# A change to a kernel

A Trainium2 kernel in raw Bass. Each change is traced through the code before it is run; then its result is given, and at the end why.

## The inputs

From the reference program:

~~~python
D_MODEL = 1024
BATCH = 1
SEQ = 512
DEPTH = 2
DEC_BATCH = 8
DEC_SEQ = 1
PAST_LEN = 4096
PAGE_SIZE = 128
N_EVEN = (DEPTH + 1) // 2
N_ODD = DEPTH // 2
GLA_HEADS = 4
GLA_DK = D_MODEL // 16
GLA_DV = D_MODEL // 8
GLA_K_WIDTH = GLA_HEADS * GLA_DK
GLA_V_WIDTH = GLA_HEADS * GLA_DV
GATE_RANK = 16
GATE_NORMALIZER = 16.0
POOL_WINDOWS = (2, 4, 8, 16)
POOL_GROUPS = len(POOL_WINDOWS)
POOL_WIDTH = D_MODEL // 2
POOL_GROUP_WIDTH = POOL_WIDTH // POOL_GROUPS
POOL_BUF = max(POOL_WINDOWS) - 1
EVEN_IN = 2 * GLA_K_WIDTH + 2 * GLA_V_WIDTH + GATE_RANK + POOL_WIDTH
RET_HEADS = 4
RET_DK = D_MODEL // RET_HEADS
RET_DV = 2 * RET_DK
RET_QK_WIDTH = RET_HEADS * RET_DK
RET_V_WIDTH = RET_HEADS * RET_DV
ODD_IN = 2 * RET_QK_WIDTH + 2 * RET_V_WIDTH
ROPE_BASE = 10000.0
D_FF = -(-8 * D_MODEL // (3 * 256)) * 256
CHUNK = 64
EPS = 1e-6
kernel_name = "hybrid_gla_pool_retnet_step"
_drawn_inputs = setup_inputs
def setup_inputs(seed: int = 0) -> dict:
    key = jax.random.key(seed)
    ks = jax.random.split(key, 24)
    f32 = jnp.float32
    def nrm(k, shape, scale):
        return jax.random.normal(k, shape, f32) * scale
    return {
        "x_prompt": nrm(ks[0], (BATCH, SEQ, D_MODEL), 1.0),
        "x_sample": nrm(ks[1], (DEC_BATCH, DEC_SEQ, D_MODEL), 1.0),
        "state_gla": nrm(ks[2], (N_EVEN, DEC_BATCH, GLA_HEADS, GLA_DK, GLA_DV), 0.5),
        "state_pool": nrm(ks[3], (N_EVEN, DEC_BATCH, POOL_BUF, POOL_WIDTH), 1.0),
        "state_ret": nrm(ks[4], (N_ODD, DEC_BATCH, RET_HEADS, RET_DK, RET_DV), 1.0),
        "norm_mix": 1.0 + nrm(ks[5], (DEPTH, D_MODEL), 0.02),
        "norm_ffn": 1.0 + nrm(ks[6], (DEPTH, D_MODEL), 0.02),
        "norm_final": 1.0 + nrm(ks[7], (D_MODEL,), 0.02),
        "w_in_even": nrm(ks[8], (N_EVEN, D_MODEL, EVEN_IN), D_MODEL ** -0.5),
        "w_gate_b": nrm(ks[9], (N_EVEN, GATE_RANK, GLA_K_WIDTH), GATE_RANK ** -0.5),
        "b_gate": nrm(ks[10], (N_EVEN, GLA_K_WIDTH), 0.1),
        "gla_gain": 1.0 + nrm(ks[11], (N_EVEN, GLA_DV), 0.02),
        "pool_w": nrm(ks[12], (N_EVEN, POOL_GROUPS, POOL_GROUP_WIDTH, POOL_GROUP_WIDTH),
                       POOL_GROUP_WIDTH ** -0.5),
        "pool_scale": 1.0 + nrm(ks[13], (N_EVEN, POOL_WIDTH), 0.02),
        "w_out_even": nrm(ks[14], (N_EVEN, GLA_V_WIDTH + POOL_WIDTH, D_MODEL),
                          (GLA_V_WIDTH + POOL_WIDTH) ** -0.5),
        "w_in_odd": nrm(ks[15], (N_ODD, D_MODEL, ODD_IN), D_MODEL ** -0.5),
        "w_out_odd": nrm(ks[16], (N_ODD, RET_V_WIDTH, D_MODEL), RET_V_WIDTH ** -0.5),
        "w_ffn_gate": nrm(ks[17], (DEPTH, D_MODEL, D_FF), D_MODEL ** -0.5),
        "w_ffn_up": nrm(ks[18], (DEPTH, D_MODEL, D_FF), D_MODEL ** -0.5),
        "w_ffn_down": nrm(ks[19], (DEPTH, D_FF, D_MODEL), D_FF ** -0.5),
    }
def setup_inputs(seed=0):
    import zlib
    import numpy as np
    out = dict(_drawn_inputs(seed))
    spreads = {}
    factors = {'norm_ffn': 2.875, 'norm_final': 2.864, 'gla_gain': 5.311, 'pool_scale': 3.709}
    for name, (base, spread) in spreads.items():
        noise = np.random.default_rng([zlib.crc32(name.encode()), seed]).standard_normal(out[name].shape)
        drawn = base * np.exp(spread * noise) if base else spread * noise
        out[name] = __import__('jax').numpy.asarray(drawn.astype(out[name].dtype))
    for name, factor in factors.items():
        out[name] = (out[name] * factor).astype(out[name].dtype)
    return out
~~~

## The kernel

This version passes the check below. Parts that the changes do not touch are left out, as marked.

~~~python
from contextlib import ExitStack
import numpy as np
import concourse.bass as bass
from concourse import mybir
F32 = mybir.dt.float32
F32R = mybir.dt.float32r
ACT = mybir.ActivationFunctionType
ALU = mybir.AluOpType
ds = bass.ds
P = 128
DM, KT = 1024, 8
NP_, NS, T = 512, 8, 520
HT = T // 2
BLK = NP_ // P
# ... lines 15 to 18 left out
HEADS = 4
# ... lines 20 to 36 left out
M_OI = M_D[0] + 8
# ... lines 38 to 43 left out
V_GAIN, V_GLA, V_PS, V_BG, V_KS, V_GM, V_N = 0, 40, 41, 45, 47, 63, 67
def build(nc, io):
# ... lines 46 to 53 left out
    whi = [fixed(f"whi{i}", [P, W_FULL], F32R) for i in range(2)]
    wlo = [fixed(f"wlo{i}", [P, W_FULL], F32R) for i in range(2)]
    x = fixed("x", [P, KT, T], F32)
    h = [fixed("h_hi", [P, KT, T], F32R), fixed("h_lo", [P, KT, T], F32R)]
# ... lines 58 to 63 stand in the diff
    vec = fixed("vec", [P, V_N], F32)
    eps = fixed("eps", [P, 8], F32)
    rt = fixed("rt", [P, 20], F32)
    rr = fixed("rr", [P, 20], F32)
# ... lines 68 to 103 left out
    o32, oh = region("o32", [P, 16, T], F32, 0)
# ... lines 105 to 109 left out
    PROB_OFF = o
# ... lines 111 to 117 left out
    sring, o = region("sring", [P, 4, 2, 512], F32, o)
    vs, o = region("vs", [64, 512], F32R, o)
    ks, o = region("ks", [P, 2, NS], F32, o)
    qs, o = region("qs", [P, 2, NS], F32, o)
    vsel, o = region("vsel", [P, NS], F32R, o)
    osel, o = region("osel", [P, P + NS], F32R, o)
    TAIL = 5632
    assert TAIL >= 1280 * 4 and TAIL + 2048 <= 4 * TB
    th, _ = region("th", [P, 512], F32R, PROB_OFF + TAIL)
    tl = at("tl", [P, 512], F32R, offset=RS_OFF)
    with ExitStack() as ctx:
        def sem(name):
            return ctx.enter_context(nc.semaphore(name))
        ps = [ctx.enter_context(nc.psum_tensor(f"ps{i}", [P, 2, 512], F32)) for i in range(2)]
        ax = [ctx.enter_context(nc.psum_tensor(f"ax{i}", [P, 512], F32)) for i in range(4)]
# ... lines 133 to 142 left out
        s_ms, s_rt, s_rr, s_bc, s_rstd = (sem("mean_square"), sem("rms"), sem("rms_inverted"),
# ... lines 144 to 164 left out
        r_pv, r_pvc, r_st, r_stc, r_sto = [sem(n) for n in (
# ... lines 166 to 171 left out
        r_vl, r_sel, r_ta, r_qs, r_th, r_tl, r_osr, r_ot, r_rc = [sem(n) for n in (
            "ret_dec_v_lo", "ret_selectors", "ret_dec_q0", "ret_dec_qsum", "ret_dec_sum_hi", "ret_dec_sum_lo",
            "ret_dec_o_rows", "ret_dec_o_turned", "ret_rstd_copied")]
        r_sq, r_acc, r_ms, r_rt, r_rr, r_bc = [sem(n) for n in (
            "ret_o_squared", "ret_squares", "ret_ms", "ret_rms", "ret_rms_inverted", "ret_rstd_spread")]
        r_sg, r_on, r_gd = sem("ret_silu"), sem("ret_normed"), sem("ret_gated")
# ... lines 178 to 183 left out
        def flat(t, i):
            return t[:, ds(i, 1), :].rearrange("p a n -> p (a n)")
# ... lines 186 to 196 left out
        def _(sp):
            def load(c, slot, src, idx, n):
# ... lines 199 to 201 left out
                sp.dma_start(raw[slot][:, 0:n],
                             src[ds(idx, 1)].rearrange("a p n -> p (a n)")).then_inc(s_raw[slot], 16)
# ... lines 204 to 213 left out
            for dst, name, s in ((ones, "ones", s_ones), (ident, "ident", s_id), (reset, "reset", s_reset),
                                 (wgb, "wgb", s_wgb), (gs, "gs", s_gsl), (poolw, "poolw", s_poolw),
                                 (pbuf, "pbuf", s_pbuf), (invc, "invc", s_invc)):
                sp.dma_start(dst[:], io[name]).then_inc(s, 16)
# ... lines 218 to 234 left out
            sp.wait_ge(r_sto, 16 * HEADS)
            for q in range(4):
                sp.wait_ge(r_so[q], 16 * HEADS * NS // 4)
        @block.scalar
        def _(act):
            def hi(c, slot, size, used):
# ... lines 241 to 243 left out
                act.activation(whi[slot][:, 0:size], raw[slot][:, 0:size], ACT.Copy).then_inc(s_whi, 1)
            def settled():
                act.sem_inc(s_astep, 1)
            def h_hi(n, m, ready):
                act.wait_ge(*ready)
                settled()
                act.activation(flat(h[0], m), flat(x, m), ACT.Copy, scale=gain(n, m)).then_inc(s_hhi, 1)
            def root(n):
# ... lines 252 to 254 left out
                act.activation(rstd[:, 0:NP_], ax[2][:], ACT.Copy)
                act.activation(rstd[:, NP_:T], ax[3][:, 72:72 + NS], ACT.Copy).then_inc(s_rstd, 1)
            act.wait_ge(s_wa, 16)
            act.activation(wa_hi[:], wa_raw[:], ACT.Copy).then_inc(s_wah, 1)
# ... lines 259 to 272 left out
            act.activation(et[:], et[:], ACT.Exp, scale=-1.0).then_inc(s_sp, 1)
# ... lines 274 to 277 left out
            act.activation(eb[:], et[:], ACT.Exp, scale=1.0 / 16).then_inc(s_eb, 1)
            act.activation(ex[:], et[:], ACT.Exp, scale=-1.0 / 16).then_inc(s_enb, 1)
            act.wait_ge(s_dl, 2)
            act.activation(ex[:, :, 0:NP_], ex[:, :, 0:NP_], ACT.Exp, scale=1.0 / 16).then_inc(s_edl, 1)
            e_hi(3)
            for b in range(BLK):
                act.wait_ge(s_vt, b + 1)
                act.activation(evtok[:, b, :], ax[b][:], ACT.Copy).then_inc(s_vtc, 1)
# ... lines 286 to 289 left out
            def pool_hi(q):
                act.wait_ge(s_mm, E_AT[f"p{q}"] + 1)
                act.activation(halves(op_hi, 4 + q), mt(E_AT[f"p{q}"]), ACT.Copy,
                               scale=vec[:, V_PS + q:V_PS + q + 1]).then_inc(s_ophi, 1)
            for q in range(4):
                act.wait_ge(s_at, q + 1)
                act.activation(att[:, q].rearrange("p b n -> p (b n)"), ax[q][:], ACT.Copy).then_inc(s_atc, 1)
            for q in range(2):
                act.wait_ge(s_kt, q + 1)
                act.activation(kdtok[:, 2 * q:2 * q + 2, :].rearrange("p b n -> p (b n)"), ax[q][:],
                               ACT.Copy).then_inc(s_ktc, 1)
# ... lines 301 to 303 left out
            act.activation(evs[:], ax[2][0:NS, :], ACT.Copy).then_inc(s_ktc, 1)
            pool_hi(1)
            e_hi(5)
            for name in E_ORDER[E_AT["g0"]:]:
# ... lines 308 to 311 left out
                if name == AFTER_O:
                    for k in range(HEADS):
                        act.wait_ge(s_o, k + 1)
                        act.activation(ev[:, k, 0:NP_], ax[k][:], ACT.Copy).then_inc(s_oc, 1)
                if name == AFTER_OD:
                    act.wait_ge(s_od, 1)
                    for r in range(2):
                        a = act.activation(ev[:, r:4:2, NP_:T], ax[r][:, 0:16].rearrange("p (i b) -> p i b", i=2), ACT.Copy)
# ... lines 320 to 322 left out
            act.activation(rt[:], ax[3][:, 64:84], ACT.Sqrt, bias=eps[:, 0:1], scale=8.0).then_inc(s_ort, 1)
            for q in range(HEADS):
                act.wait_ge(s_og, q + 1)
                act.activation(op_hi[:, q, :], tmp[q][:], ACT.Copy).then_inc(s_ophi, 1)
# ... lines 327 to 330 left out
            def ffn(l):
                c0, m0, d0, dm = C_F[l], M_F[l], C_D[l], M_D[l]
                nrm = 1 + 2 * l
                def pair(i, size, first=False):
                    for j in range(2):
                        n = 2 * i + j
                        g = FT * l + n
                        if first and j == 0:
# ... lines 339 to 341 left out
                        act.activation(t1[:], t0[:], ACT.Silu).then_inc(s_sg, 1)
# ... lines 343 to 345 left out
                        act.activation(flat(hid_hi, n), t3[:], ACT.Copy).then_inc(s_hidhi, 1)
                pair(0, W_FULL, first=True)
# ... lines 348 to 360 left out
            ffn(0)
            act.wait_ge(s_mm, M_OI)
            act.activation(vsel[:], ones[:, 8:16], ACT.Copy).then_inc(r_sel, 1)
            act.wait_ge(s_out, M_OI)
# ... lines 365 to 373 stand in the diff
                               ACT.Copy).then_inc(r_osc, 1)
            def finish_root(hp):
                act.wait_ge(r_ms, hp + 1)
                act.activation(rt[:, 0:5], ax[3][:, 64:69], ACT.Sqrt, bias=eps[:, 0:1], scale=2.0).then_inc(r_rt, 1)
            def finish_copy(hp):
                act.wait_ge(r_bc, hp + 1)
                act.activation(rs[:, 0:NP_], ax[2][:], ACT.Copy)
                act.activation(rs[:, NP_:T], ax[3][:, 72:72 + NS], ACT.Copy).then_inc(r_rc, 1)
            def decay(hh, b):
                n = 8 * hh + b
                act.wait_ge(r_in[b % 4], 16 * (2 * hh + b // 4 + 1))
                settled()
                act.activation(sring[:, b % 4].rearrange("p t n -> p (t n)"), sring[:, b % 4].rearrange("p t n -> p (t n)"),
# ... lines 387 to 397 stand in the diff
                def chunk(n):
                    hi(C_OI + 6 * hh + n + 2, n % 2, W_FULL, (s_mm, m0 + 2 * n + 2))
# ... lines 400 to 419 stand in the diff
                    act.wait_ge(r_z, 1)
                act.activation(vs[0:NS, :], ax[3][0:NS, :], ACT.Copy).then_inc(r_trc, 1)
                decay(hh, 0)
                decay(hh, 1)
                def silu(q):
                    act.wait_ge(s_out, m0 + 8 + q + 1)
                    if not first:
                        act.wait_ge(r_gd, 4 * hh)
                    act.activation(rg[:, q, :], tmp[q][:], ACT.Silu).then_inc(r_sg, 1)
# ... lines 429 to 439 stand in the diff
                    settled()
                    for b in range(2):
# ... lines 442 to 452 stand in the diff
                    settled()
                    act.activation(o32[:, ds(4 * hh + q, 1), 0:NP_].rearrange("p a n -> p (a n)"), ax[q % 2][:],
                                   ACT.Copy).then_inc(r_pvc, 1)
                def state(q):
# ... lines 457 to 495 stand in the diff
                out_hi(12 + q)
            with act.Fori(0, N_OO // 2) as i:
                for j in range(2):
# ... lines 499 to 504 left out
        def _(dve):
            def lo(c, slot, size):
                dve.wait_ge(s_whi, c + 1)
                dve.tensor_tensor(wlo[slot][:, 0:size], raw[slot][:, 0:size], whi[slot][:, 0:size].bitcast(F32),
                                  ALU.subtract).then_inc(s_wlo, 1)
            def h_lo(n, m):
                dve.wait_ge(s_hhi, 8 * n + m + 1)
                dve.scalar_tensor_tensor(out=flat(h[1], m), in0=flat(x, m), scalar=gain(n, m),
                                         in1=flat(h[0], m).bitcast(F32), op0=ALU.mult,
                                         op1=ALU.subtract).then_inc(s_hlo, 1)
# ... lines 515 to 517 left out
            def taken(m, par, out, other=None, op=ALU.mult):
# ... lines 519 to 521 left out
            dve.tensor_tensor(wa_lo[:], wa_raw[:], wa_hi[:].bitcast(F32), ALU.subtract).then_inc(s_wal, 1)
# ... lines 523 to 533 left out
            def z_tile(i):
                m = E_AT[f"z{i}"]
                dve.wait_ge(s_mm, m + 1)
                dve.tensor_scalar(halves(ex, i), mt(m), vec[:, V_BG + i:V_BG + i + 1], None, ALU.add).then_inc(s_out, 1)
# ... lines 538 to 541 left out
            for t in range(2):
                a = dve.tensor_tensor(a16[:, HT * t:HT * t + HT], ax[t][0:16, 0:HT], rstd[0:16, HT * t:HT * t + HT], ALU.mult)
# ... lines 544 to 554 left out
            dve.scalar_tensor_tensor(out=eb[:], in0=ex[:], scalar=0.0, in1=et[:], op0=ALU.min,
                                     op1=ALU.subtract).then_inc(s_la, 1)
            dve.wait_ge(s_la, 1)
            dve.wait_ge(s_reset, 16)
            for i in range(2):
                dve.tensor_tensor_scan(et[:, i, 0:NP_], reset[:], eb[:, i, 0:NP_], 0.0, ALU.mult, ALU.add).then_inc(s_b, 1)
# ... lines 561 to 564 left out
            dve.scalar_tensor_tensor(out=eq[:, :, 0:NP_], in0=eq[:, :, 0:NP_], scalar=0.125, in1=eb[:, :, 0:NP_],
                                     op0=ALU.mult, op1=ALU.mult).then_inc(s_qe, 1)
            dve.tensor_scalar(eq[:, :, NP_:T], eq[:, :, NP_:T], 0.125, None, ALU.mult).then_inc(s_qe, 1)
# ... lines 568 to 570 left out
            dve.tensor_tensor(ke[:, :, 0:NP_], ek[:, :, 0:NP_], ex[:, :, 0:NP_], ALU.mult).then_inc(s_ke, 1)
            dve.wait_ge(s_ke, 1)
            for i in range(2):
                dve.tensor_tensor(ex[:, i, 0:NP_].rearrange("p (c n) -> p c n", n=CH),
                                  et[:, i, CH - 1:NP_:CH].unsqueeze(2).to_broadcast([P, NCH, CH]),
                                  et[:, i, 0:NP_].rearrange("p (c n) -> p c n", n=CH), ALU.subtract).then_inc(s_dl, 1)
            e_take("v2", halves(ev, 2))
            dve.wait_ge(s_edl, 1)
            dve.tensor_tensor(ek[:, :, 0:NP_], ek[:, :, 0:NP_], ex[:, :, 0:NP_], ALU.mult).then_inc(s_kd, 1)
            dve.wait_ge(s_gsl, 16)
            dve.wait_ge(s_qe, 4)
            dve.tensor_tensor(gs[:].rearrange("p i b n -> p (i b) n"), gs[:].rearrange("p i b n -> p (i b) n"),
                              eas[:].rearrange("p i b -> p (i b)").unsqueeze(2).to_broadcast([P, 2 * NS, P]),
                              ALU.mult).then_inc(s_gsd, 1)
# ... lines 585 to 591 left out
            def pool_group(g):
                u, wdw = tmp[g % 2], 2 << g
                pooled = (rs, acc)[g % 2]
# ... lines 595 to 604 left out
                for lv in range(g + 1):
                    d, nxt = 1 << lv, (t2, t3)[lv % 2]
# ... lines 607 to 615 left out
                dve.scalar_tensor_tensor(out=pooled[:, NP_:T], in0=cur[:, 16:24], scalar=1.0 / wdw, in1=u[:, NP_:T],
                                         op0=ALU.mult, op1=ALU.subtract).then_inc(s_pm, 1)
# ... lines 618 to 636 left out
            for b in range(NS):
                dve.wait_ge(s_vb, b // 2 + 1)
                for i in range(2):
                    dve.scalar_tensor_tensor(out=gs[:, i, b, :],
                                             in0=ax[b // 2][:, 256 * (b % 2) + 128 * i:256 * (b % 2) + 128 * i + 128],
                                             scalar=ek[:, i, NP_ + b:NP_ + b + 1], in1=gs[:, i, b, :], op0=ALU.mult,
                                             op1=ALU.add).then_inc(s_dn, 1)
# ... lines 644 to 647 left out
            for c in range(NCH):
                for i in range(2):
# ... lines 650 to 652 left out
                    else:
                        dve.wait_ge(s_st, n - 1)
                        dve.scalar_tensor_tensor(out=states[:, i, c, :], in0=states[:, i, c - 1, :],
                                                 scalar=elast[:, i, c:c + 1], in1=u, op0=ALU.mult,
                                                 op1=ALU.add).then_inc(s_st, 1)
# ... lines 658 to 667 left out
            for q in range(HEADS):
                dve.wait_ge(s_obc, q + 1)
                dve.scalar_tensor_tensor(out=ev[:, q, 0:NP_], in0=ev[:, q, 0:NP_], scalar=vec[:, V_GLA:V_GLA + 1],
                                         in1=ax[q % 3][:], op0=ALU.mult, op1=ALU.mult)
                dve.scalar_tensor_tensor(out=ev[:, q, NP_:T], in0=ev[:, q, NP_:T], scalar=vec[:, V_GLA:V_GLA + 1],
                                         in1=ax[3][:, 96 + 8 * q:104 + 8 * q], op0=ALU.mult, op1=ALU.mult).then_inc(s_on, 1)
                dve.wait_ge(s_on, q + 1)
                dve.wait_ge(s_gs, q + 1)
                dve.tensor_tensor(tmp[q][:], ev[:, q, :], gsil[:, q, :], ALU.mult).then_inc(s_og, 1)
                dve.wait_ge(s_ophi, 5 + q)
                dve.tensor_tensor(op_lo[:, q, :], tmp[q][:], op_hi[:, q, :].bitcast(F32), ALU.subtract).then_inc(s_oplo, 1)
            def residual(m, par, row):
                taken(m, par, halves(x, row), halves(x, row), ALU.add)
# ... lines 681 to 686 left out
            def ffn(l):
                c0, m0, d0, dm = C_F[l], M_F[l], C_D[l], M_D[l]
                def pair(i, size, first=False):
                    for j in range(2):
                        n = 2 * i + j
                        g = FT * l + n
                        if first and j == 0:
# ... lines 694 to 697 left out
                            else:
                                for q in range(4):
                                    dve.wait_ge(r_so[q], 16 * HEADS * NS // 4)
                        want(dve, s_sg, g)
                        taken(m0 + 2 * n, m0 % 2, two(t0))
                        taken(m0 + 2 * n + 1, (m0 + 1) % 2, two(t2))
# ... lines 704 to 706 left out
                        dve.tensor_tensor(t3[:], t2[:], t1[:], ALU.mult).then_inc(s_hid, 1)
                        lo(c0 + n + 2, j, size)
                        dve.wait_ge(s_hidhi, g + 1)
                        dve.tensor_tensor(flat(hid_lo, n), t3[:], flat(hid_hi, n).bitcast(F32),
                                          ALU.subtract).then_inc(s_hidlo, 1)
                pair(0, W_FULL, first=True)
# ... lines 713 to 729 left out
            def finish_invert(hp):
                dve.wait_ge(r_rt, hp + 1)
                dve.reciprocal(rr[:, 0:5], rt[:, 0:5]).then_inc(r_rr, 1)
            def finish_gate(hp, q):
                o = flat(o32, 4 * hp + q)
                dve.wait_ge(r_rc, hp + 1)
                dve.wait_ge(r_sg, 4 * hp + q + 1)
                dve.tensor_tensor(o, o, rs[:], ALU.mult).then_inc(r_on, 1)
                dve.wait_ge(r_on, 4 * hp + q + 1)
                dve.tensor_tensor(o, o, flat(rg, q), ALU.mult).then_inc(r_gd, 1)
            def new_state(hh, b):
                dve.wait_ge(r_vb, 8 * hh + b + 1)
                dve.wait_ge(r_g, 8 * hh + b + 1)
                dve.wait_ge(r_ks, hh + 1)
                for t in range(2):
                    a = dve.scalar_tensor_tensor(out=sring[:, b % 4, t, :], in0=ax[2][:], scalar=ks[:, t, b:b + 1],
                                                 in1=sring[:, b % 4, t, :], op0=ALU.mult, op1=ALU.add)
# ... lines 747 to 758 stand in the diff
                def chunk(n):
                    lo(C_OI + 6 * hh + n + 2, n % 2, W_FULL)
                if first:
# ... lines 762 to 764 left out
                    for i in range(2):
                        dve.tensor_tensor(cs[:, i, :], cs[:, i, :], rstd[:], ALU.mult).then_inc(r_csr, 1)
                for t in range(4):
                    if t == 2 and not first:
# ... lines 769 to 781 stand in the diff
                    for u in range(2):
                        dve.wait_ge(s_mm, m0 + t + u + 1)
                        src = ps[(M_OI + t + u) % 2][:, :, 0:HT]
                        dve.tensor_tensor(two(tmp[u]), src, halves(cs, 0), ALU.mult)
                        dve.tensor_tensor(two(tmp[2 + u]), src, halves(cs, 1), ALU.mult).then_inc(s_out, 1)
                    dve.wait_ge(s_out, m0 + t + 2)
                    dve.tensor_tensor(dst[:, 0, :], t0[:], t3[:], ALU.subtract).then_inc(r_rot, 1)
                    dve.tensor_tensor(dst[:, 1, :], t1[:], t2[:], ALU.add).then_inc(r_rot, 1)
                rope(4, rq, 0)
# ... lines 791 to 797 stand in the diff
                dve.tensor_copy(qs[:], rq[:, :, NP_:T])
                dve.tensor_scalar(ks[:], rk[:, :, NP_:T], 1.0 / 16, None, ALU.mult).then_inc(r_ks, 1)
                dve.wait_ge(r_trc, 7 * hh + 5)
                dve.wait_ge(r_z, 1)
                dve.tensor_tensor(vs[32:32 + NS, :], ax[3][0:NS, :], vs[0:NS, :].bitcast(F32), ALU.subtract).then_inc(r_vl, 1)
                if not first:
# ... lines 804 to 807 left out
                def probs(j):
# ... lines 809 to 812 left out
                    dve.tensor_tensor(prob[:, at_:at_ + n], ax[j % 2][:, 0:n], dec[:, 0:n], ALU.mult).then_inc(r_p, 1)
                g_tile(0)
                probs(0)
# ... lines 816 to 851 stand in the diff
                out_lo(n)
            with dve.Fori(0, N_OO // 2) as i:
                for j in range(2):
# ... lines 855 to 861 left out
            for m in range(KT):
                dve.scalar_tensor_tensor(out=x[:, m, :], in0=x[:, m, :], scalar=gain(4, m), in1=rstd[:], op0=ALU.mult,
                                         op1=ALU.mult).then_inc(s_y, 1)
        @block.gpsimd
        def _(pool):
            pool.memset(eps[:], EPS).then_inc(s_eps, 1)
            def squares(n, m, ready):
                pool.wait_ge(*ready)
                if m == 0:
                    if n:
                        pool.wait_ge(s_ms, n)
                    pool.tensor_tensor(acc[:], x[:, m, :], x[:, m, :], ALU.mult).then_inc(s_acc, 1)
                else:
                    pool.wait_ge(s_acc, 8 * n + m)
                    pool.tensor_tensor(sq[:], x[:, m, :], x[:, m, :], ALU.mult).then_inc(s_sq, 1)
                    pool.wait_ge(s_sq, 7 * n + m)
                    pool.tensor_tensor(acc[:], acc[:], sq[:], ALU.add).then_inc(s_acc, 1)
            for m in range(KT):
                squares(0, m, (s_x[m // 2], 16))
            for q in range(HEADS):
# ... lines 882 to 893 left out
            for q in range(HEADS):
# ... lines 895 to 898 left out
                pool.tensor_tensor((sq, acc)[q % 2][:], ev[:, q, :], ev[:, q, :], ALU.mult).then_inc(s_osq, 1)
            pool.wait_ge(s_oms, 4)
            for n, m0 in ((1, M_EO), (2, M_D[0])):
                for m in range(KT):
                    squares(n, m, (s_out, m0 + m + 1))
# ... lines 904 to 924 stand in the diff
                    pool.dma_start(io["ret_s"][ds(4 * b + hh, 1)].rearrange("a p n -> p (a n)"),
                                   sring[:, b % 4, :, :].rearrange("p t n -> p (t n)")).then_inc(r_so[b % 4], 16)
                    if b + 3 < NS or not last:
                        if b or not first:
                            pool.wait_ge(r_so[(b + 3) % 4], 16 * (2 * hh + (b + 3) // 4))
                            pool.wait_ge(r_qs, 8 * hh + b)
                            pool.sem_inc(s_pstep, 1)
                        dec_load(hh + (b + 3) // NS, (b + 3) % NS)
                    if b == 1 and not last:
# ... lines 934 to 939 stand in the diff
                               rst[:].rearrange("p t n -> p (t n)")).then_inc(r_sto, 16)
            pool.wait_ge(s_mm, M_OI)
            pool.memset(vs[:].bitcast(F32), 0.0).then_inc(r_z, 1)
            pool.dma_start(dec[:], io["dec"][0]).then_inc(r_d, 16)
            for b in range(3):
                dec_load(0, b)
            pool.wait_ge(s_ms, 3)
            head(0)
# ... lines 948 to 954 stand in the diff
                    squares(n, m, (s_out, m0 + m + 1))
        @block.tensor
        def _(pe):
            def product(m, par, ks_, lhs, rhs, first, last, before=None, after=None, count=True, banks=None):
                dst = banks or [ps[par][:, t, 0:HT] for t in range(2)]
                if first and not (isinstance(m, int) and m == 2):
                    want(pe, s_out, m - 1)
                for n, (kw, kx) in enumerate(ks_):
                    if before:
                        before(kx)
                    for q, (a, b) in enumerate(((0, 0), (0, 1), (1, 0))):
                        for t in range(2):
                            ins = pe.matmul(dst[t], lhs(a, kw), rhs[b][:, kx, HT * t:HT * t + HT],
                                            start=(first and n == 0 and q == 0), stop=(last and n == len(ks_) - 1 and q == 2))
                    if after:
                        after(n)
                if count:
                    ins.then_inc(s_mm if last else s_half, 1)
# ... lines 973 to 977 left out
            def mean_square(src, col, sem_):
                for i, (a, _, _) in enumerate(BLOCKS):
                    ins = pe.matmul(ax[3][:, col + i:col + i + 1], src[:, a:a + P], ones[:, 0:1], start=True, stop=True)
                ins.then_inc(sem_, 1)
            def spread_blocks(bank, col, rcol, blocks):
                for i in blocks:
                    a, c, n = BLOCKS[i]
                    dst = ax[bank][:, a:a + P] if i < BLK else ax[3][:, col:col + NS]
                    ins = pe.matmul(dst, rr[:, rcol + i:rcol + i + 1].to_broadcast([P, P]), ident[:, c:c + n],
# ... lines 987 to 990 left out
            def norm_sum(n):
# ... lines 992 to 995 left out
                mean_square(acc, 64, s_ms)
# ... lines 997 to 1004 left out
            def e_tile(name):
# ... lines 1006 to 1018 left out
                elif name[0] == "p":
# ... lines 1020 to 1024 left out
                    src = (rs, acc)[g % 2]
                    for t in range(2):
                        ins = pe.matmul(ps[m % 2][:, t, 0:HT], poolw[:, g, :], src[:, HT * t:HT * t + HT],
# ... lines 1028 to 1035 left out
            def gla_turn_v():
                for b in range(BLK):
# ... lines 1038 to 1040 left out
                    for q in range(4):
                        ins = pe.transpose(ax[b][:, P * q:P * q + P], ev[:, q, P * b:P * b + P], ident[:])
                    ins.then_inc(s_vt, 1)
            def gla_att():
                pe.wait_ge(s_qe, 2)
                pe.wait_ge(s_ke, 1)
                for q in range(HEADS):
# ... lines 1048 to 1053 left out
            def gla_turn_k():
                pe.wait_ge(s_kd, 1)
                for q in range(2):
                    pe.wait_ge(s_atc, q + 1)
                    for b in range(2):
                        for i in range(2):
                            ins = pe.transpose(ax[q][:, 256 * b + P * i:256 * b + P * i + P],
                                               ek[:, i, P * (2 * q + b):P * (2 * q + b) + P], ident[:])
# ... lines 1062 to 1089 left out
            def gla_out():
                pe.wait_ge(s_st, 2 * NCH)
                for q in range(HEADS):
# ... lines 1093 to 1128 left out
            for q in range(HEADS):
                pe.wait_ge(s_oc, 4)
                pe.wait_ge(s_osq, q + 1)
                mean_square((sq, acc)[q % 2], 64 + 5 * q, s_oms)
            pe.wait_ge(s_orr, 1)
            pe.wait_ge(s_odc, 1)
            for q in range(HEADS):
                spread_blocks(3, 96 + 8 * q, 5 * q, [BLK])
            for q in range(HEADS):
# ... lines 1138 to 1154 left out
            def ffn(l):
                c0, m0, d0, dm = C_F[l], M_F[l], C_D[l], M_D[l]
                def pair(i, first=False):
                    for j in range(2):
                        n = 2 * i + j
                        pe.wait_ge(s_wlo, c0 + n + 1)
                        for u in range(2):
                            start = first and j == 0 and u == 0
# ... lines 1163 to 1165 left out
                pair(0, first=True)
# ... lines 1167 to 1179 left out
            def dec_out(hh, b):
                if b == 0:
                    pe.wait_ge(r_vl, hh + 1)
                    if isinstance(hh, int) and hh == 0:
                        pe.wait_ge(r_sel, 3)
                pe.wait_ge(r_tl, 8 * hh + b + 1)
                for part in (th, tl):
                    ins = pe.matmul(ax[3][:], osel[:, NS - 1 - b:NS - 1 - b + P], part[:], start=(b == 0 and part is th),
                                    stop=(b == NS - 1 and part is tl))
                ins.then_inc(r_os, 1)
            def turn_out(hp):
# ... lines 1191 to 1201 stand in the diff
            def head(hh):
                m0 = M_OI + 12 * hh
                first = isinstance(hh, int) and hh == 0
                def tile_(t):
                    if t % 2 == 0:
                        pe.wait_ge(s_wlo, C_OI + 6 * hh + t // 2 + 1)
                    start = first and t == 0
                    product(m0 + t, (M_OI + t) % 2, KS, weights((t // 2) % 2, P * (t % 2), 256), h, True, True,
                            before=h_ready(2) if start else None, after=norm_inside(2) if start else None)
                def turn_v(b):
                    if b < 2:
                        if not first:
# ... lines 1214 to 1217 left out
                    for q in range(4):
                        ins = pe.transpose(ax[b % 2][:, P * q:P * q + P], rv[:, q, P * b:P * b + P], ident[:])
                    ins.then_inc(r_tr, 1)
                def turn_vs():
                    if not first:
                        pe.wait_ge(r_rc, hh)
                    for q in range(4):
                        ins = pe.transpose(ax[3][0:NS, P * q:P * q + P], rv[:, q, NP_:T], ident[:])
# ... lines 1226 to 1233 left out
                def turn_k(q):
                    pe.wait_ge(r_p, 4 * hh + 3 + q)
                    for b in range(2):
                        for i in range(2):
                            ins = pe.transpose(ax[q][:, 256 * b + P * i:256 * b + P * i + P],
                                               rk[:, i, P * (2 * q + b):P * (2 * q + b) + P], ident[:])
                    ins.then_inc(r_tr, 1)
                def pv(q):
                    pe.wait_ge(*((r_trc, 7 * hh + 6 + q) if q < 2 else (r_pvc, 4 * hh + q - 1)))
# ... lines 1243 to 1249 left out
                def state(q):
                    pe.wait_ge(r_pvc, 4 * hh + 3 + q)
# ... lines 1252 to 1254 left out
                def spread_v(b):
                    want(pe, r_sn, 8 * hh + b)
                    if b == 0:
                        pe.wait_ge(r_vl, hh + 1)
                        if first:
                            pe.wait_ge(r_sel, 3)
                            pe.wait_ge(s_rstd, 3)
# ... lines 1262 to 1286 stand in the diff
                scores(0)
                scores(1)
                spread_v(0)
# ... lines 1290 to 1318 stand in the diff
            last = HEADS - 1
            def out_part(n, a, b, after=None):
                if a == 0:
                    pe.wait_ge(s_wlo, C_OO + n + 1)
# ... lines 1323 to 1334 stand in the diff
                for j in range(2):
                    n = 2 * i + j
                    pe.wait_ge(s_wlo, C_OO + n + 1)
                    product(M_OO + n, (M_OO + j) % 2, [(k, k) for k in OO_ORDER], weights(j, 0, P), (o_hi, o_lo), True,
# ... lines 1339 to 1350 left out
def tables():
# ... lines 1352 to 1356 left out
    gamma = 1.0 - 2.0 ** (-5.0 - np.arange(HEADS))
# ... lines 1358 to 1364 left out
    return dict(cs=cs, dec=dec, kscale=kscale.astype(f), gm=gm.astype(f), reset=reset,
                invc=np.tile(inv[None], (P, 1, 1)).astype(f), ident=np.eye(P, dtype=f),
# ... lines 1367 to 1369 left out
def kernel(**inputs):
# ... lines 1371 to 1377 left out
    for hh in range(HEADS):
# ... lines 1379 to 1382 left out
    arrays = dict(
# ... lines 1384 to 1396 left out
        ret_in=v["state_ret"][0].reshape(NS * HEADS, P, 1024),
        cs=c["cs"], dec=c["dec"], reset=c["reset"], invc=c["invc"], ident=c["ident"], ones=c["ones"])
    outs = dict(y=(P, KT, T), gla_p=(P, 2, P), gla_s=(P, 2, NS, P), rows=(P, 4, NS + 1, 15),
                ret_p=(HEADS, P, 1024), ret_s=(NS * HEADS, P, 1024))
# ... lines 1401 to 1408 left out
    return (y[None, :NP_], y[NP_:, None],
            r["out_gla_p"].transpose(1, 0, 2).reshape(1, 1, HEADS, 64, P),
            r["out_gla_s"].transpose(2, 1, 0, 3).reshape(1, NS, HEADS, 64, P),
            rows[None, NS:], rows[None, :NS],
            r["out_ret_p"].reshape(1, 1, HEADS, 256, 512),
            r["out_ret_s"].reshape(1, NS, HEADS, 256, 512))
~~~

## The check

Each version is built for the chip and then run in the instruction-level simulator with its race detector on. The run must end, and the outputs must be finite and agree with the reference within bounds. A version can fail by a data race, a semaphore race, a deadlock, NaN or inf, wrong values, a read of memory that it has not written, or a refusal by the build. The simulator fills memory that was never written with NaN and refuses most reads of bytes that still belong to an earlier tile.

## Change 1, to the kernel above

~~~diff
--- before.py
+++ after.py
@@ -58,6 +58,7 @@
     rstd, acc, sq, rs, t0, t1, t2, t3 = [fixed(n, [P, T], F32)
                                          for n in ("rstd", "acc", "sq", "rs", "t0", "t1", "t2", "t3")]
     tmp = [t0, t1, t2, t3]
+    qbuf = [sq, acc]
     RS_OFF = cursor[0] - 5 * ((TB + 31) // 32 * 32)
     ident = fixed("ident", [P, P], F32)
     ones = fixed("ones", [P, 16], F32)
@@ -365,9 +366,11 @@
             act.activation(osel[:], rstd[:, 0:P + NS], ACT.Copy, scale=0.0).then_inc(r_sel, 1)
             act.wait_ge(r_sel, 2)
             act.activation(osel[:, NS - 1:NS], ones[:, 1:2], ACT.Copy).then_inc(r_sel, 1)
-            def finish_o(hp):
+            def finish_rows(hp):
+                act.wait_ge(r_sg, 4 * hp + 4)
                 act.wait_ge(r_os, 8 * hp + 8)
-                act.activation(acc[0:NS, 0:512], ax[3][0:NS, :], ACT.Copy).then_inc(r_osr, 1)
+                act.activation(t2[0:NS, 0:512], ax[3][0:NS, :], ACT.Copy).then_inc(r_osr, 1)
+            def finish_turned(hp):
                 act.wait_ge(r_ot, hp + 1)
                 settled()
                 act.activation(o32[:, ds(4 * hp, 4), NP_:T], ax[3][:, 0:32].rearrange("p (d b) -> p d b", d=4),
@@ -387,11 +390,11 @@
                                ACT.Copy, scale=vec[:, ds(V_GM + hh, 1)]).then_inc(r_g, 1)
             def q_first(hh, b):
                 act.wait_ge(r_sn, 8 * hh + b + 1)
-                act.activation(sq[:, 0:512], sring[:, b % 4, 0, :], ACT.Copy, scale=qs[:, 0, b:b + 1]).then_inc(r_ta, 1)
+                act.activation(qbuf[b % 2][:, 0:512], sring[:, b % 4, 0, :], ACT.Copy, scale=qs[:, 0, b:b + 1]).then_inc(r_ta, 1)
             def sum_hi(hh, b):
                 want(act, r_os, 8 * hh + b)
                 act.wait_ge(r_qs, 8 * hh + b + 1)
-                act.activation(th[:], sq[:, 0:512], ACT.Copy).then_inc(r_th, 1)
+                act.activation(th[:], qbuf[b % 2][:, 0:512], ACT.Copy).then_inc(r_th, 1)
             def head(hh):
                 m0 = M_OI + 12 * hh
                 first = isinstance(hh, int) and hh == 0
@@ -400,20 +403,21 @@
                 if first:
                     root(2)
                 else:
-                    q_first(hh - 1, 7)
                     sum_hi(hh - 1, 7)
+                    finish_rows(hh - 1)
                 chunk(0)
                 if not first:
-                    finish_o(hh - 1)
+                    finish_turned(hh - 1)
                 chunk(1)
+                if not first:
+                    finish_root(hh - 1)
                 for b in range(BLK):
                     act.wait_ge(r_tr, 7 * hh + b + 1)
                     act.activation(vtok[:, b, :], ax[b % 2][:], ACT.Copy).then_inc(r_trc, 1)
                     if b == 1:
                         chunk(2)
-                if not first:
-                    finish_root(hh - 1)
-                    finish_copy(hh - 1)
+                    if b == 0 and not first:
+                        finish_copy(hh - 1)
                 chunk(3)
                 act.wait_ge(r_tr, 7 * hh + 5)
                 if first:
@@ -429,11 +433,12 @@
                 silu(0)
                 decay(hh, 2)
                 q_first(hh, 0)
+                sum_hi(hh, 0)
                 silu(1)
                 chunk(4)
-                sum_hi(hh, 0)
                 decay(hh, 3)
                 q_first(hh, 1)
+                sum_hi(hh, 1)
                 silu(2)
                 for q in range(2):
                     act.wait_ge(r_tr, 7 * hh + 6 + q)
@@ -442,11 +447,11 @@
                         a = act.activation(ktok[:, 2 * q + b, :], ax[q][:, 256 * b:256 * b + 256], ACT.Copy,
                                            scale=vec[:, ds(V_KS + 4 * hh + 2 * q + b, 1)])
                     a.then_inc(r_trc, 1)
-                sum_hi(hh, 1)
                 q_first(hh, 2)
+                sum_hi(hh, 2)
                 silu(3)
                 chunk(5)
-                sum_hi(hh, 2)
+                decay(hh, 4)
                 q_first(hh, 3)
                 def pv(q):
                     act.wait_ge(r_pv, 4 * hh + q + 1)
@@ -457,39 +462,41 @@
                     act.wait_ge(r_st, 2 * hh + q + 1)
                     act.activation(rst[:, q, :], ax[q][:], ACT.Copy).then_inc(r_stc, 1)
                 pv(0)
-                decay(hh, 4)
+                sum_hi(hh, 3)
                 pv(1)
-                sum_hi(hh, 3)
                 q_first(hh, 4)
+                decay(hh, 5)
                 pv(2)
-                decay(hh, 5)
+                sum_hi(hh, 4)
                 pv(3)
-                sum_hi(hh, 4)
                 q_first(hh, 5)
                 decay(hh, 6)
+                sum_hi(hh, 5)
                 state(0)
-                sum_hi(hh, 5)
                 q_first(hh, 6)
                 decay(hh, 7)
+                sum_hi(hh, 6)
                 state(1)
-                sum_hi(hh, 6)
+                q_first(hh, 7)
             head(0)
             with act.Fori(1, HEADS) as hh:
                 head(hh)
-            q_first(HEADS - 1, 7)
             sum_hi(HEADS - 1, 7)
             def out_hi(n):
                 k = OO_ORDER[n]
                 act.activation(o_hi[:, k, :], o32[:, k, :], ACT.Copy).then_inc(s_ohi, 1)
-            for n in range(8):
+            for n in range(4):
                 out_hi(n)
+            finish_rows(HEADS - 1)
+            for n in range(4, 8):
+                out_hi(n)
+            finish_turned(HEADS - 1)
             act.wait_ge(r_sto, 16 * HEADS)
             out_hi(8)
             out_hi(9)
-            finish_o(HEADS - 1)
+            finish_root(HEADS - 1)
             out_hi(10)
             out_hi(11)
-            finish_root(HEADS - 1)
             finish_copy(HEADS - 1)
             for q in range(4):
                 act.wait_ge(r_gd, 4 * (HEADS - 1) + q + 1 if q < 2 else 16)
@@ -747,12 +754,13 @@
                 a.then_inc(r_sn, 1)
             def q_sum(hh, b):
                 dve.wait_ge(r_ta, 8 * hh + b + 1)
-                dve.scalar_tensor_tensor(out=sq[:, 0:512], in0=sring[:, b % 4, 1, :], scalar=qs[:, 1, b:b + 1],
-                                         in1=sq[:, 0:512], op0=ALU.mult, op1=ALU.add).then_inc(r_qs, 1)
+                buf = qbuf[b % 2][:, 0:512]
+                dve.scalar_tensor_tensor(out=buf, in0=sring[:, b % 4, 1, :], scalar=qs[:, 1, b:b + 1], in1=buf,
+                                         op0=ALU.mult, op1=ALU.add).then_inc(r_qs, 1)
             def sum_lo(hh, b):
                 want(dve, r_os, 8 * hh + b)
                 dve.wait_ge(r_th, 8 * hh + b + 1)
-                dve.tensor_tensor(tl[:], sq[:, 0:512], th[:].bitcast(F32), ALU.subtract).then_inc(r_tl, 1)
+                dve.tensor_tensor(tl[:], qbuf[b % 2][:, 0:512], th[:].bitcast(F32), ALU.subtract).then_inc(r_tl, 1)
             def head(hh):
                 m0 = M_OI + 12 * hh
                 first = isinstance(hh, int) and hh == 0
@@ -769,13 +777,14 @@
                         dve.wait_ge(r_os, 8 * hh)
                     taken(m0 + t, (M_OI + t) % 2, halves(rv, t))
                     if t == 0 and not first:
-                        q_sum(hh - 1, 7)
                         sum_lo(hh - 1, 7)
                     if t == 1:
                         chunk(0)
                     if t == 3:
                         chunk(1)
                 dve.wait_ge(r_csr, 2)
+                if not first:
+                    finish_invert(hh - 1)
                 def rope(t, dst, k):
                     want(dve, r_rot, 4 * hh + 2 * k)
                     want(dve, r_sg, 4 * hh)
@@ -791,7 +800,6 @@
                 chunk(2)
                 if not first:
                     dve.wait_ge(r_sto, 16 * hh)
-                    finish_invert(hh - 1)
                 rope(6, rk, 1)
                 chunk(3)
                 dve.wait_ge(r_rot, 4 * hh + 4)
@@ -816,36 +824,38 @@
                 probs(1)
                 new_state(hh, 0)
                 q_sum(hh, 0)
+                sum_lo(hh, 0)
                 g_tile(1)
                 chunk(4)
                 probs(2)
                 probs(3)
-                sum_lo(hh, 0)
                 new_state(hh, 1)
                 q_sum(hh, 1)
+                sum_lo(hh, 1)
                 g_tile(2)
-                sum_lo(hh, 1)
                 new_state(hh, 2)
                 q_sum(hh, 2)
+                sum_lo(hh, 2)
                 g_tile(3)
                 chunk(5)
-                for b in range(2, 7):
+                new_state(hh, 3)
+                q_sum(hh, 3)
+                for b in range(3, 7):
+                    new_state(hh, b + 1)
                     sum_lo(hh, b)
-                    new_state(hh, b + 1)
-                    if b < 6:
-                        q_sum(hh, b + 1)
+                    q_sum(hh, b + 1)
             head(0)
             with dve.Fori(1, HEADS) as hh:
                 head(hh)
-            q_sum(HEADS - 1, 7)
             sum_lo(HEADS - 1, 7)
             def out_lo(n):
                 k = OO_ORDER[n]
                 dve.wait_ge(s_ohi, n + 1)
                 dve.tensor_tensor(o_lo[:, k, :], o32[:, k, :], o_hi[:, k, :].bitcast(F32), ALU.subtract).then_inc(s_olo, 1)
             for n in range(12):
+                if n == 10:
+                    finish_invert(HEADS - 1)
                 out_lo(n)
-            finish_invert(HEADS - 1)
             for q in range(4):
                 finish_gate(HEADS - 1, q)
             for n in range(12, 16):
@@ -904,21 +914,31 @@
             def dec_load(hh, b):
                 pool.dma_start(sring[:, b % 4, :, :].rearrange("p t n -> p (t n)"),
                                io["ret_in"][ds(4 * b + hh, 1)].rearrange("a p n -> p (a n)")).then_inc(r_in[b % 4], 16)
-            def finish_squares(hp):
+            def squares_prompt(hh, q):
+                src = o32[:, ds(4 * hh + q, 1), 0:NP_].rearrange("p a n -> p (a n)")
+                if q == 0:
+                    pool.wait_ge(r_sg, 4 * hh + 4)
+                else:
+                    pool.wait_ge(r_acc, 5 * hh + q)
+                pool.wait_ge(r_pvc, 4 * hh + q + 1)
+                dst = (t1 if q else t0)[:, 0:NP_]
+                pool.tensor_tensor(dst, src, src, ALU.mult).then_inc(r_sq if q else r_acc, 1)
+                if q:
+                    pool.wait_ge(r_sq, 5 * hh + q)
+                    pool.tensor_tensor(t0[:, 0:NP_], t0[:, 0:NP_], t1[:, 0:NP_], ALU.add).then_inc(r_acc, 1)
+            def squares_decode(hp):
+                pool.wait_ge(r_acc, 5 * hp + 4)
                 pool.wait_ge(r_osc, hp + 1)
-                for q in range(4):
-                    dst = acc if q == 0 else sq
-                    src = flat(o32, 4 * hp + q)
-                    if q:
-                        pool.wait_ge(r_acc, 4 * hp + q)
-                    pool.tensor_tensor(dst[:], src, src, ALU.mult).then_inc(r_sq if q else r_acc, 1)
-                    if q:
-                        pool.wait_ge(r_sq, 3 * hp + q)
-                        pool.tensor_tensor(acc[:], acc[:], sq[:], ALU.add).then_inc(r_acc, 1)
+                src = o32[:, ds(4 * hp, 4), NP_:T]
+                pool.tensor_tensor(t1[:, 0:4 * NS].rearrange("p (d b) -> p d b", d=4), src, src, ALU.mult).then_inc(r_sq, 1)
+                pool.wait_ge(r_sq, 5 * hp + 4)
+                pool.tensor_tensor(t1[:, 4 * NS:6 * NS], t1[:, 0:2 * NS], t1[:, 2 * NS:4 * NS], ALU.add).then_inc(r_sq, 1)
+                pool.wait_ge(r_sq, 5 * hp + 5)
+                pool.tensor_tensor(t0[:, NP_:T], t1[:, 4 * NS:5 * NS], t1[:, 5 * NS:6 * NS], ALU.add).then_inc(r_acc, 1)
             def head(hh, last=False):
                 first = isinstance(hh, int) and hh == 0
                 if not first:
-                    finish_squares(hh - 1)
+                    squares_decode(hh - 1)
                 for b in range(NS):
                     pool.wait_ge(r_sn, 8 * hh + b + 1)
                     pool.sem_inc(s_pstep, 1)
@@ -934,6 +954,8 @@
                         pool.wait_ge(r_p, 4 * hh + 4)
                         pool.sem_inc(s_pstep, 1)
                         pool.dma_start(dec[:], io["dec"][ds(hh + 1, 1)].rearrange("a p n -> p (a n)")).then_inc(r_d, 16)
+                    for q in {4: (0, 1), 5: (2,), 6: (3,)}.get(b, ()):
+                        squares_prompt(hh, q)
                 pool.wait_ge(r_stc, 2 * hh + 2)
                 pool.sem_inc(s_pstep, 1)
                 pool.dma_start(io["ret_p"][ds(hh, 1)].rearrange("a p n -> p (a n)"),
@@ -948,7 +970,7 @@
             with pool.Fori(1, HEADS - 1) as hh:
                 head(hh)
             head(HEADS - 1, last=True)
-            finish_squares(HEADS - 1)
+            squares_decode(HEADS - 1)
             pool.wait_ge(r_ms, 4)
             for n, m0 in ((3, M_OO), (4, M_D[1])):
                 for m in range(KT):
@@ -1191,11 +1213,11 @@
                 pe.wait_ge(r_osr, hp + 1)
                 pe.sem_inc(s_tstep, 1)
                 for d in range(4):
-                    ins = pe.transpose(ax[3][:, NS * d:NS * d + NS], acc[0:NS, P * d:P * d + P], ident[0:NS, 0:NS])
+                    ins = pe.transpose(ax[3][:, NS * d:NS * d + NS], t2[0:NS, P * d:P * d + P], ident[0:NS, 0:NS])
                 ins.then_inc(r_ot, 1)
             def finish_sum(hp):
-                pe.wait_ge(r_acc, 4 * hp + 4)
-                mean_square(acc, 64, r_ms)
+                pe.wait_ge(r_acc, 5 * hp + 5)
+                mean_square(t0, 64, r_ms)
             def finish_spread(hp):
                 pe.wait_ge(r_rr, hp + 1)
                 spread(2, 72, 0, r_bc)
@@ -1262,25 +1284,23 @@
                     pe.matmul(ax[2][:], vsel[0:64, b:b + 1].to_broadcast([64, P]), vs[:], start=True, stop=True).then_inc(r_vb, 1)
                 tile_(0)
                 if not first:
-                    dec_out(hh - 1, 6)
+                    dec_out(hh - 1, 7)
                 tile_(1)
                 if not first:
-                    dec_out(hh - 1, 7)
+                    turn_out(hh - 1)
                 tile_(2)
+                tile_(3)
                 if not first:
-                    turn_out(hh - 1)
-                tile_(3)
+                    finish_sum(hh - 1)
                 tile_(4)
+                if not first:
+                    finish_spread(hh - 1)
                 turn_v(0)
                 turn_v(1)
                 tile_(5)
                 turn_v(2)
                 turn_v(3)
-                if not first:
-                    finish_sum(hh - 1)
                 tile_(6)
-                if not first:
-                    finish_spread(hh - 1)
                 tile_(7)
                 turn_vs()
                 tile_(8)
@@ -1290,29 +1310,30 @@
                 tile_(9)
                 scores(2)
                 scores(3)
+                dec_out(hh, 0)
                 spread_v(1)
                 tile_(10)
                 turn_k(0)
                 turn_k(1)
-                dec_out(hh, 0)
+                dec_out(hh, 1)
                 spread_v(2)
                 tile_(11)
-                dec_out(hh, 1)
+                dec_out(hh, 2)
                 spread_v(3)
                 pv(0)
                 pv(1)
-                dec_out(hh, 2)
                 spread_v(4)
+                dec_out(hh, 3)
                 pv(2)
                 pv(3)
-                dec_out(hh, 3)
                 spread_v(5)
+                dec_out(hh, 4)
                 state(0)
-                dec_out(hh, 4)
                 spread_v(6)
+                dec_out(hh, 5)
                 state(1)
-                dec_out(hh, 5)
                 spread_v(7)
+                dec_out(hh, 6)
             head(0)
             with pe.Fori(1, HEADS) as hh:
                 head(hh)
@@ -1323,12 +1344,9 @@
                 product(M_OO + n, (M_OO + n) % 2, [(k, k) for k in OO_ORDER[a:b]], weights(n % 2, 0, P), (o_hi, o_lo),
                         a == 0, b == 16, before=(lambda k: pe.wait_ge(s_olo, OO_ORDER.index(k) + 1)) if n == 0 else None,
                         after=after, count=b == 16)
-            dec_out(last, 6)
-            out_part(0, 0, 12, lambda n: {3: lambda: dec_out(last, 7),
-                                          9: lambda: turn_out(last)}.get(n, lambda: None)())
-            out_part(1, 0, 12)
-            finish_sum(last)
-            finish_spread(last)
+            out_part(0, 0, 12, lambda n: {1: lambda: dec_out(last, 7), 5: lambda: turn_out(last),
+                                          8: lambda: finish_sum(last)}.get(n, lambda: None)())
+            out_part(1, 0, 12, lambda n: finish_spread(last) if n == 1 else None)
             out_part(0, 12, 16)
             out_part(1, 12, 16)
             with pe.Fori(1, N_OO // 2) as i:
~~~

### Trace

**1. Hunks in order.**
- `qbuf = [sq, acc]`: alias list, no new space.
- Act: `finish_o` splits into `finish_rows` (ax[3] to t2, waits `r_sg`, `r_os`) and `finish_turned`.
- Act `q_first`, `sum_hi`: buffer `qbuf[b % 2]`.
- Act `head`: `sum_hi` follows its `q_first` sooner, `q_first(hh, 7)` moves into the head, finish calls move earlier, decays shift.
- Act tail: finish calls spread among `out_hi`.
- DVE `q_sum`, `sum_lo`: `qbuf`; `finish_invert` before the first `rope`; last loop reordered; tail.
- Pool: `squares_prompt` (t0, t1) at b = 4, 5, 6; `squares_decode`; 5 counts per head in `r_acc` and `r_sq`.
- PE: `turn_out` reads t2, `finish_sum` reads t0, `dec_out` one step earlier throughout, tail calls moved.

**2. qbuf reuse.** Can `q_first(hh, b)` overwrite a buffer that `sum_lo(hh, b-2)` still reads? `q_first` waits `r_sn >= 8hh+b+1`, from `new_state(hh, b)`. DVE order is ns0 qs0 sl0, ns1 qs1 sl1, ns2 qs2 sl2, ns3 qs3, then ns4 sl3 qs4, ns5 sl4 qs5, ns6 sl5 qs6, ns7 sl6 qs7. For b=5, sl3 precedes ns5; for b=7, sl5 precedes ns7. Across heads, sl6 precedes the next ns0, and sl7 (at t=0) precedes the next ns1. The Trainium skill states that VectorE is strict FIFO and that an op held by the drain starts after the pipe empties. `sum_hi(b-2)` is covered too, since `sum_lo` waits `r_th`. Each RAW has its wait: `r_ta`, `r_qs`, `r_th`.

**3. acc and sq against their norm uses.** First use: head 0 writes sq and acc after `root(2)` in the Act stream, which follows the norm sum. Last use: `squares(3, …)` on Pool writes acc after `r_ms >= 4`. The chain sl7 → `r_tl` → `dec_out(3,7)` → `r_os` 32 → `finish_rows` → `r_osr` → `turn_out` → `r_ot` → `finish_turned` → `r_osc` → `squares_decode` → `r_acc` 20 → `finish_sum` → `r_ms` 4 covers both buffers.

**4. t0, t1, t2 during the head.** Are they still tmp buffers when Pool writes t0 and t1? `squares_prompt(hh, 0)` waits `r_sg >= 4hh+4`, so all four silus have read tmp, and those followed the DVE writes through `s_out`. `finish_rows` waits the same value before writing t2. Next writer: `rope(4, rq, 0)` of the next head. It follows `finish_invert`, which waits `r_rt`, hence `r_ms`, hence PE's reads of t0 and, earlier, of t2; Pool's reads of t1 end before `r_acc` 5hp+5. With `finish_invert` above that rope this order holds.

**5. Pool counts.** Head 0: q=0 gives `r_acc` 1. q=1 waits `r_acc` 1, gives `r_sq` 1, waits 1, gives `r_acc` 2. q=3 ends at `r_acc` 4, `r_sq` 3. `squares_decode(0)` waits `r_acc` 4, gives `r_sq` 4, waits 4, gives 5, waits 5, gives `r_acc` 5. PE waits 5hp+5 = 5. Head 3 runs 15 to 20 likewise. Every RAW on Pool and the reuse of t1 sit behind a wait.

Values: t1[0:16]+t1[16:32] gives d0+d2 and d1+d3, and then columns 32:40 + 40:48 give the full sum in t0[:, 512:520]. Prompt columns 0:512 are filled earlier, so `mean_square(t0, …)` reads only written columns. o32 is read before gating: `finish_gate` waits `r_rc`, downstream of `r_ms`. The Pool operands are all SBUF, which is legal.

**6. th and tl aliases.** tl sits at `RS_OFF`, five buffers back from t3's end, which is rs. Can the earlier `sum_lo(hh, 0)` overwrite rs while gating reads it? `silu(0)` waits `r_gd >= 4hh` before `sum_hi(hh, 0)`, whose `r_th` gates `sum_lo`; gating is complete. Conversely `finish_copy` writes rs after `r_bc`, downstream of `dec_out(hh-1, 7)`.

th lies at `PROB_OFF + TAIL`; the region's other users are in omitted lines. The printed `dve.wait_ge(r_os, 8 * hh)` at t=2 suggests rv rows 2 and 3. `sum_hi(hh, 0)` follows Act's wait `r_tr` 7hh+5, so all rv transposes are over, matmuls completing in order.

**7. ax[2] and ax[3].** Does anything enter ax[3] between `dec_out` 0 and 7? `turn_vs` precedes 0, whose `r_vl` wait covers both readers of ax[3]. After 7: `finish_rows` reads, `turn_out` waits `r_osr`, `finish_sum` waits `r_acc` after `r_osc`, `finish_spread` waits `r_rr` after `r_rt`, and `turn_vs` waits `r_rc` = hh. ax[2]: `finish_spread` follows DVE's ns7 by way of `r_rr`; `spread_v(0)` waits `r_vl`, whose `r_trc` 7hh+5 lies behind `finish_copy` on Act. No two engines overlap in a bank.

**8. Deadlock at a head's start (hh=1).** PE tile 0 → DVE `taken`, then sl7 (`sum_hi` 7 needs `r_os` 7, from `dec_out(0, 6)` at the previous head's end) → `dec_out` 7 → `finish_rows`; tile 1 → chunk 0 (`s_mm` m0+2); `turn_out` → `finish_turned` → Pool; tiles 2 and 3 need `s_out` from t=0 and 1 → chunk 1; `finish_sum` → `finish_root` → `finish_invert`; tile 4; `finish_spread`; `turn_v(0)` → vtok 0 → `finish_copy`. Each wait points backwards.

**9. Deadlock in the middle and end.** `dec_out(hh,0)` before `spread_v(1)` needs sl0, behind ns0 and `sum_hi(0)`, fed by silu 0; tile 9 is already issued for g_tile(1). sl1 precedes g_tile(2); tile 10 precedes `dec_out(1)`. sl2 precedes g_tile(3); tile 11 precedes `dec_out(2)`. ns4 precedes sl3, and `spread_v(4)` precedes `dec_out(3)`; decay 4 moved ahead of `q_first(3)`. ns5/sl4, ns6/sl5 and ns7/sl6 match spread 5, 6, 7 before dec 4, 5, 6.

Decay 4 needs Pool's b=1 load (`r_so[0]`, `r_qs` 8hh+1), and decay 7 the b=4 load, issued before that trip's `squares_prompt`. The squares wait `r_pvc` up to 4hh+4, which needs no later Pool work.

**10. Tail.** `dec_out(last, 7)` after n=1, `turn_out` after n=5: `finish_rows` stands after `out_hi(3)`, and products 4 and 5 need only later Act copies. `out_hi(8)` follows `finish_turned`. `finish_sum` after n=8 releases `finish_root` (after `out_hi(9)`), then DVE's `finish_invert` at n=10, then products 10 and 11. `finish_spread` runs inside `out_part(1, …)` and feeds `finish_copy`. No cycle.

**11. Weighing.** The riskiest new access is Pool's use of t0 as the sum of squares; `finish_invert(hh - 1)` before the first `rope` closes it against reuse, and `r_sg` closes it at the start. No fault was found in the printed lines. What remains is the omitted alias map and omitted waits. Forecast: the version passes.

Verdict before the run: it passes the check (chance of passing: 87 in 100).

### Result

The version passed the check.

## Why change 1 passed

A near version deadlocked:

~~~text
DeadlockException: Deadlock detected!
simulate(): machine quiescent with 52 timeline(s) still parked — deadlock:
  core 0 I-1189: parked on SemWait { wait: SyncWait { sync_type: semaphore, id: 218, ant_name: Some("ret_ms"), wait_mode: sem_ge_imm, wait_value: Some(4), wait_reg: None }, receive_overhead_ns: 8 }
  core 0 I-2431: parked on SemWait { wait: SyncWait { sync_type: semaphore, id: 219, ant_name: Some("ret_rms"), wait_mode: sem_ge_imm, wait_value: Some(4), wait_reg: None }, receive_overhead_ns: 7 }
[cut]
~~~

From that version to this one:

~~~diff
--- before.py
+++ after.py
@@ -1346,5 +1346,5 @@
                         after=after, count=b == 16)
             out_part(0, 0, 12, lambda n: {1: lambda: dec_out(last, 7), 5: lambda: turn_out(last),
-                                          10: lambda: finish_sum(last)}.get(n, lambda: None)())
+                                          8: lambda: finish_sum(last)}.get(n, lambda: None)())
             out_part(1, 0, 12, lambda n: finish_spread(last) if n == 1 else None)
             out_part(0, 12, 16)
~~~

The place that could most easily break is the tail's wait cycle between PE, Act and DVE. `product` calls `after(n)` after the matmuls of index n, and its `before` waits `s_olo >= OO_ORDER.index(k) + 1`. Index n therefore needs `out_lo(n)`, which needs `out_hi(n)`.

Act runs `out_hi(8)`, `out_hi(9)`, then `finish_root(HEADS - 1)`, which waits `r_ms >= 4`; only then come `out_hi(10)` and `out_hi(11)`. So `finish_sum(last)`, which raises `r_ms` to 4, must be issued before index 10 of the product. The line `8: lambda: finish_sum(last)` does this: indices 0 to 8 need only `out_hi(0)` to `out_hi(8)`.

In the near version, `10: lambda: finish_sum(last)` put it after index 10. PE then waits for `s_olo` 11, hence for `out_hi(10)`, which stands behind `finish_root`, which waits for `finish_sum`. The message shows waits parked on `ret_ms` at 4 and `ret_rms` at 4, the latter matching `finish_invert(HEADS - 1)` before `out_lo(10)`. It does not name engines, and PE's own wait is cut, so that leg is likely, from the code. The deciding rule comes from the code: each engine's stream meets its waits in program order.

On a chip. No chip run of this version is shown, and a pass in the simulator leaves that open.

The trace in hindsight. The forecast was right, and step 10 decided it: `finish_sum` after n=8 releases `finish_root`, then `finish_invert`, then products 10 and 11. It did not say that n=10 would be too late.

On step 2: across heads the buffer 0 reuse is also covered by `r_os` at 8hh, which needs `r_tl`. Recounted: 5 `r_acc` and 5 `r_sq` per head, 20 at the end.

Step 6 on th, and step 3's first use after `root(2)`, rest partly on left-out lines. The pass settles the doubt about unseen aliases for the simulator only.

To carry over. When finishing work is moved into a product whose operands another engine prepares, find the last index whose operand is ready before that engine's wait, and check that the producer is issued no later than that index.
